# A change to a kernel

A Trainium2 kernel in raw Bass. Each change is traced through the code before it is run; then its result is given, and at the end why.

## The inputs

From the reference program:

~~~python
D_MODEL = 2048
BATCH = 1
SEQ = 256
DEPTH = 2
GRID_W = 64
A_HEAD_DIM = 128
A_WIDTH = D_MODEL // 2
A_HEADS = A_WIDTH // A_HEAD_DIM
HGRN_CHUNK = 64
B_WIDTH = D_MODEL // 2
B_GROUP_DIM = 128
B_GROUPS = B_WIDTH // B_GROUP_DIM
B_CHUNK = 128
IN0_COLS = 5 * A_WIDTH + 2 * B_WIDTH
MIX0_WIDTH = A_WIDTH + B_WIDTH
C_HEAD_DIM = 128
C_Q_HEADS = D_MODEL // C_HEAD_DIM
C_KV_HEADS = C_Q_HEADS // 4
C_GROUP = C_Q_HEADS // C_KV_HEADS
C_Q_BLOCK = 128
ROPE_THETA = 10000.0
IN1_COLS = (C_Q_HEADS + 2 * C_KV_HEADS) * C_HEAD_DIM
MIX1_WIDTH = C_Q_HEADS * C_HEAD_DIM
D_FF = 5632
CONV_W = 3
N_EVEN = (DEPTH + 1) // 2
N_ODD = DEPTH // 2
ALPHA = (2.0 * DEPTH) ** 0.25
BETA = (8.0 * DEPTH) ** -0.25
LN_EPS = 1e-5
RMS_EPS = 1e-6
DEPTH_2 = 1
D_RNN = 2048
RNN_BLOCKS = 16
RNN_BLOCK_W = D_RNN // RNN_BLOCKS
CONV_W_2 = 4
LRU_C = 8.0
HEAD_DIM = 128
HEADS_PER_GROUP = 8
DILATED_GROUPS = ((128, 1), (512, 4), (2048, 16))
N_GROUPS = len(DILATED_GROUPS)
ATTN_BLOCK = 128
def setup_inputs(seed=0):
    out = dict(first_inputs(seed))
    for name, value in second_inputs(seed + 1).items():
        if name != "x":
            out[name + "_2"] = value
    return out
def setup_inputs(seed=0):
    import zlib
    import numpy as np
    out = dict(_drawn_inputs(seed))
    spreads = {}
    factors = {'hgrn_lb_table': 4.589,
     'hgrn_norm_g': 8.0,
     'gmlp_ln_g': 8.0,
     'gmlp_ln_b': 8.0,
     'gmlp_bias': 8.0,
     'q_norm_g': 8.0,
     'k_norm_g': 8.0,
     'ffn_conv_b': 3.836,
     'b_rg_2': 8.0,
     'b_ig_2': 8.0,
     'ln_post_g_2': 3.938}
    for name, (base, spread) in spreads.items():
        noise = np.random.default_rng([zlib.crc32(name.encode()), seed]).standard_normal(out[name].shape)
        drawn = base * np.exp(spread * noise) if base else spread * noise
        out[name] = __import__('jax').numpy.asarray(drawn.astype(out[name].dtype))
    for name, factor in factors.items():
        out[name] = (out[name] * factor).astype(out[name].dtype)
    return out
~~~

## The kernel

This version passes the check below. Parts that the changes do not touch are left out, as marked.

~~~python
import math
from contextlib import ExitStack
import numpy as np
import concourse.bass as bass
from concourse import mybir
from concourse.alu_op_type import AluOpType as ALU
F32 = mybir.dt.float32
F32R = mybir.dt.float32r
I32 = mybir.dt.int32
ACT = mybir.ActivationFunctionType
AX = mybir.AxisListType.X
P = 128
T = 256
# ... lines 14 to 18 left out
HT = 1024 // P
CK, CF = 4, 4
CHUNK = CK * CF * P
NRAW, NHI = 4, 3
# ... lines 23 to 34 left out
TASK0, CHUNK0, NTASK, NCHUNK_OF = {}, {}, {}, {}
# ... lines 36 to 40 left out
NCHUNKS = _c
# ... lines 42 to 52 left out
FEEDS = {"mix0_out": ("up0", 0), "down0": ("attn_in", 1), "attn_out": ("up1", 2), "down1": ("rnn_in", 3)}
FED_BY = {nxt: (name, occ) for name, (nxt, occ) in FEEDS.items()}
PARS = [("hgrn_lb_table", 3 * HT), ("hgrn_norm_g", HT),
# ... lines 56 to 59 left out
PAR0, _c = {}, 0
for _name, _n in PARS:
    PAR0[_name] = _c
    _c += _n
NPAR = _c
ROWS = ["ln1_g0", "ln1_b0", "ln2_g0", "ln2_b0", "ln1_g1", "ln1_b1", "ln2_g1", "ln2_b1", "ln_pre", "ln_post"]
CONS = [("ident", P), ("seg_start", T), ("fw_mask", 4 * P), ("bw_mask", 4 * P),
# ... lines 67 to 69 left out
CON0, _c = {}, 0
for _name, _n in CONS:
    CON0[_name] = _c
    _c += _n
NCON = _c
def program(nc, d):
    ctx = ExitStack()
    with ctx:
        base = (nc.sbuf_base + 63) // 64 * 64
        at = [base]
        def place(name, shape, dt=F32, offset=None):
            size = 4 * int(np.prod(shape[1:]))
# ... lines 82 to 84 left out
            return nc.alloc_sbuf_tensor_at(name, shape, dt, offset=offset)
        raw0 = at[0]
        raw = place("w_raw", [P, NRAW, CHUNK])
        wlo = place("w_lo", [P, NRAW, CHUNK], F32R, raw0)
        whi = place("w_hi", [P, NHI, CHUNK], F32R)
# ... lines 90 to 98 left out
        par = place("par", [P, NPAR])
        ident = place("ident", [P, P])
        ones = place("ones", [P, P])
        eps = place("eps", [P, 8])
        lbs = place("lower_bound", [P, 4 * HT])
# ... lines 104 to 109 left out
        def over(start, pieces):
            out, o = [], start
            for shape in pieces:
                names[0] += 1
                out.append(place(f"over{names[0]}", shape, F32, o))
                o += (4 * int(np.prod(shape[1:])) + 31) // 32 * 32
            return out, o
        acc = ctx.enter_context(nc.psum_tensor("acc", [P, 8, 2 * T], F32))
        (gpad, vpad, gconv, vconv), end = over(W0, [[P, 4, T + 2], [P, 4, T + 2], [P, 4, T], [P, 4, T]])
        assert end <= W0 + WSIZE
        (_, etmp), end = over(W0, [[P, 5 * T], [P, 4, T]])
# ... lines 121 to 130 left out
        (pre_squares,), _ = over(U0, [[P, 2, DM]])
        (last_squares,), _ = over(U0 + 4 * 32 * T, [[P, 2, DM]])
        (y_tok,), _ = over(U0 + 4 * 48 * T, [[P, 2, DM]])
        (post_row,), _ = over(U0 + 4 * 80 * T, [[P, DM]])
        def sem(name):
            return ctx.enter_context(nc.semaphore(name))
# ... lines 137 to 142 stand in the diff
        x_landed = [sem("x_landed%d" % q) for q in range(4)]
        par_landed = sem("par_landed")
        con_landed = sem("con_landed")
        consts_ready = sem("consts_ready")
        lb_exp = sem("lb_exp")
        lb_max = sem("lb_max")
        x_hi = sem("x_hi")
        z_landed = sem("z_landed")
        rows_landed = sem("rows_landed")
        pre_landed = sem("pre_landed")
        post_landed = sem("post_landed")
        block_done = sem("block_done")
        ln_var = sem("ln_var")
        ln_std = sem("ln_std")
        ln_shift = sem("ln_shift")
        tok_norm = sem("tok_norm")
        x_tok = sem("x_tok")
        turned = sem("turned")
        z_norm = sem("z_norm")
        squares = sem("squares")
        out_ready = sem("out_ready")
        out_stored = sem("out_stored")
        block = ctx.enter_context(nc.Block())
        on = [name for name, _, _ in STAGES]
        def col(name, i=0, n=1):
            return par[:, bass.ds(PAR0[name] + i, n)]
# ... lines 169 to 174 left out
        def cast_chunk(act, n):
            act.wait_ge(raw_landed[n % NRAW], 16 * (n // NRAW + 1))
            if n >= NHI:
                act.wait_ge(chunk_used, n - NHI + 1)
            act.activation(whi[:, n % NHI, :], raw[:, n % NRAW, :], ACT.Copy).then_inc(weights_hi, 1)
        def split_chunk(dve, n):
# ... lines 181 to 186 stand in the diff
            for i in range(NTASK[name] // 2):
                for t in range(per):
                    for c in range(1, nch):
# ... lines 190 to 199 stand in the diff
                                piece(eng, n + 3)
                            if not (last or evicts) and after_task:
                                after_task(i, t, TASK0[name] + i * per + t, n)
        def multiply(pe, name, moving, ready=None, extra=None, banks_read=None, before_k=None, by_token=()):
            per, nch = 2, NCHUNK_OF[name]
            for i in range(NTASK[name] // 2):
                for t in range(per):
                    pe.wait_ge(acc_free, TASK0[name] + i * per + t + 1)
                    if banks_read:
                        banks_read(i, t)
                    for c in range(nch):
                        n = CHUNK0[name] + i * (per * nch) + t * nch + c
                        if extra:
# ... lines 213 to 223 stand in the diff
                        first = before_k and isinstance(i, int) and (i, t) == (0, 0)
                        if first and c == nch - 1:
                            for kk in range(CK):
                                before_k(CK * c + kk)
                        for f, kk in places:
# ... lines 229 to 234 stand in the diff
                            if k == 0:
                                nc.tensor.matmul(*both, start=True, stop=False)
                                last = nc.tensor.matmul(*rest, start=False, stop=False)
                            else:
                                nc.tensor.matmul(*rest, start=False, stop=False)
                                last = nc.tensor.matmul(*both, start=False,
                                                        stop=(k == CK * nch - 1))
                        last.then_inc(chunk_used, 1)
        def token_chunk(c, n, bank0, nch):
            for kk in range(CK):
                k = CK * c + kk
                at0 = kk * CF * P
                hi, lo = whi[:, n % NHI, at0:at0 + CF * P], wlo[:, n % NRAW, at0:at0 + CF * P]
                for b in range(2):
                    dst = acc[:, bank0 + b, :]
                    x_hi_b, x_lo_b = (xhl[:, k, x0 + b * P:x0 + (b + 1) * P] for x0 in (0, T))
                    nc.tensor.matmul(dst, x_hi_b, hi, start=(k == 0), stop=False)
                    nc.tensor.matmul(dst, x_hi_b, lo, start=False, stop=False)
                    last = nc.tensor.matmul(dst, x_lo_b, hi, start=False, stop=(k == CK * nch - 1))
            return last
        def multiply_by_token(pe, name, moving, ready=None, banks_read=None):
            per, nch = 2, NCHUNK_OF[name]
            for i in range(NTASK[name] // 2):
                for t in range(per):
# ... lines 259 to 265 stand in the diff
                        pe.wait_ge(weights_split, n + 1)
                        if c < nch - 1:
                            places = [(b, kk) for kk in range(CK) for b in range(2)]
# ... lines 269 to 285 stand in the diff
            return hid[:, k, a:b]
        def ready_from(name):
            def ready(pe, c):
                pe.wait_ge(moving_ready, READY0[name] + c + 1)
            return ready
        def halves(bank):
            return acc[:, bank, :].rearrange("p (h n) -> p n h", h=2)
        def read_out(dst, bank):
            return nc.vector.tensor_reduce(dst, halves(bank), AX, ALU.add)
        def dve_store(first_tile):
            def after(i, t, task, n):
                nc.vector.wait_ge(chunk_used, n + 1)
                for f in range(CF):
# ... lines 299 to 301 left out
        def keep_clock(pe, n):
            for _ in range(n):
# ... lines 304 to 306 left out
        def lo_part(dve, q, src, count, dst=None):
            dst = xhl[:, 4 * q:4 * q + 4, :] if dst is None else dst
            dve.wait_ge(x_hi, count)
            nc.vector.tensor_tensor(dst[:, :, T:2 * T], src, dst[:, :, 0:T].bitcast(F32), ALU.subtract)\
                .then_inc(moving_ready, 1)
        def hi_part(act, q, src, dst=None):
            dst = xhl[:, 4 * q:4 * q + 4, :] if dst is None else dst
            nc.scalar.activation(dst[:, :, 0:T], src, ACT.Copy).then_inc(x_hi, 1)
        def wait_block(eng, name, q, b, n):
            if b == 0:
                eng.wait_ge(block_done, BLOCK0[name] + q + 1)
            else:
                eng.wait_ge(chunk_used, n + 1)
        def part(b, at0, n):
            return z[:, b, at0:at0 + n]
        def affine(dve, b, at0, n):
            zp = part(b, at0, n)
            dve.scalar_tensor_tensor(zp, zp, moments[:, b, 0:1], row_g[:, at0:at0 + n], ALU.subtract, ALU.mult)
            dve.drain()
            return dve.scalar_tensor_tensor(zp, zp, rst[:, b:b + 1], row_b[:, at0:at0 + n], ALU.mult, ALU.add)
        def group_cols(g):
            return GROUPS[g][0] * P, GROUPS[g][1] * P
        def group_affine(dve, nxt, g, b):
            at0, n = group_cols(g)
            if nxt == "rnn_in":
                o = dve.scalar_tensor_tensor(u_tok[:, b, at0:at0 + n], part(b, at0, n), rst[:, b:b + 1],
                                             pre_row[:, at0:at0 + n], ALU.mult, ALU.mult)
            elif g < 2:
                o = affine(dve, b, at0, n)
            else:
                zp = part(b, at0, n)
                dve.wait_ge(tok_norm, 6 * FED_BY[nxt][1] + 2 * (g - 2) + b + 1)
                dve.tensor_tensor(zp, zp, row_g[:, at0:at0 + n], ALU.mult)
                dve.drain()
                o = dve.tensor_tensor(zp, zp, row_b[:, at0:at0 + n], ALU.add)
            if b:
                o.then_inc(x_tok, 1)
        def group_norm(act, occ, g, b):
            zp = part(b, *group_cols(g))
            act.wait_ge(ln_shift, 2 * occ + b + 1)
# ... lines 347 to 354 left out
        def dve_store_half(hf):
            by_feature = dve_store(dil_tile(0, 0) if hf == 0 else None)
            def after(i, t, task, n):
# ... lines 358 to 361 left out
                dve.wait_ge(chunk_used, n + 1)
                first = dil_tile(hf, 2 * i + t)
                if (i, t) in V_BY_TOKEN:
                    for b in range(2):
                        o = dve.tensor_copy(flat(tiles(first + 2 * b, 2)), acc[:, 4 * t + b, :])
                else:
                    for f in range(CF):
# ... lines 369 to 371 left out
        def dve_residual(name):
            occ = FEEDS[name][1]
            def after(i, t, task, n):
# ... lines 375 to 377 left out
                for b in range(2):
# ... lines 379 to 381 left out
                    if b:
                        o.then_inc(acc_free, 1)
                    dve.drain()
                    dve.bn_stats(stats[:, b, q, :], zp)
# ... lines 386 to 394 stand in the diff
                        else:
                            dve_shift(dve, b)
                            group_affine(dve, FEEDS[name][0], 0, b)
            return after
# ... lines 399 to 403 left out
        def pair_lo(dve, nxt, j):
            dve.wait_ge(x_hi, READY0[nxt] + j + 1)
            dst = xhl[:, 2 * j:2 * j + 2, :]
            dve.tensor_tensor(dst[:, :, T:2 * T], pair_ps(j), dst[:, :, 0:T].bitcast(F32), ALU.subtract)               .then_inc(moving_ready, 1)
        def pair_hi(act, nxt, j):
            act.wait_ge(turned, NPAIR * FED_BY[nxt][1] + j + 1)
            act.activation(xhl[:, 2 * j:2 * j + 2, 0:T], pair_ps(j), ACT.Copy).then_inc(x_hi, 1)
        def group_turn(pe, nxt, g):
            src = u_tok if nxt == "rnn_in" else z
            k0, n = GROUPS[g]
            pe.wait_ge(x_tok, NGROUP * FED_BY[nxt][1] + g + 1)
            for k in range(k0, k0 + n):
                for b in range(2):
                    o = pe.transpose(acc[:, 4 + k // 2 % 4, (k % 2) * T + b * P:(k % 2) * T + (b + 1) * P],
                                     src[:, b, k * P:(k + 1) * P], ident[:])
                if k % 2:
                    o.then_inc(turned, 1)
        def turn_before(pe, nxt):
            def before_k(k):
                if k in TURN_BEFORE:
                    group_turn(pe, nxt, TURN_BEFORE[k])
                if k % 2 == 0:
                    pe.wait_ge(moving_ready, READY0[nxt] + k // 2 + 1)
            return before_k
        def norm_pe(pe, nxt):
            keep_clock(pe, 16)
            group_turn(pe, nxt, 0)
        def norm_dve(dve, name):
            nxt = FEEDS[name][0]
            if name == "down1":
# ... lines 434 to 437 left out
                group_affine(dve, nxt, 0, 0)
                group_affine(dve, nxt, 0, 1)
            group_affine(dve, nxt, 1, 0)
            pair_lo(dve, nxt, 0)
            group_affine(dve, nxt, 1, 1)
# ... lines 443 to 448 stand in the diff
                group_affine(dve, nxt, 3, b)
            split_chunk(dve, CHUNK0[nxt] + 2)
        def norm_act(act, name):
            nxt, occ = FEEDS[name]
            def root(b):
# ... lines 454 to 459 stand in the diff
                    for q in range(4):
                        act.wait_ge(z_norm, 4 * b + q + 1)
                        act.activation(pre_squares[:, b, 512 * q:512 * q + 512], part(b, 512 * q, 512), ACT.Square,
                                       accum_out=parts[:, b, q:q + 1]).then_inc(squares, 1)
# ... lines 464 to 466 left out
            if norms:
                group_norm(act, occ, 2, 0)
            pair_hi(act, nxt, 0)
            if norms:
                for g, b in ((2, 1), (3, 0), (3, 1)):
                    group_norm(act, occ, g, b)
            pair_hi(act, nxt, 1)
            if norms:
                for b in range(2):
                    group_norm(act, occ, 4, b)
            for j in (2, 3):
                pair_hi(act, nxt, j)
            cast_chunk(act, CHUNK0[nxt] + 2)
        def first_act(name, between):
            def run(i, t, c):
                if isinstance(i, int) and (i, t) == (0, 0) and c < 3:
                    for j in (2 * c + 2, 2 * c + 3):
                        pair_hi(nc.scalar, name, j)
                    if name == "rnn_in" and c == 1:
                        nc.scalar.dma_start(w_gates[:], d["w_gates"]).then_inc(ru["con"], 16)
                    if name == "attn_in" and c == 1:
                        for dst, cn, n in ((cos1, "rope1_cos", T), (sin1, "rope1_sin", T)):
                            nc.scalar.dma_start(dst[:], d["con"][:, CON0[cn]:CON0[cn] + n]).then_inc(at_["con"], 16)
# ... lines 490 to 510 left out
        def load_row(act, dst, row, landed):
            act.dma_start(dst, d["rows"][row:row + 1, :].partition_broadcast(P)).then_inc(landed, 16)
        def tail_act(name):
            occ = FEEDS[name][1]
            def run(i, t, c):
                act = nc.scalar
                if (i, t, c) == (0, 1, 1):
                    if name.startswith("down"):
                        act.wait_ge(hid_ready, (int(name[4]) + 1) * FG + 1)
                    load_row(act, row_g[:], 2 * occ, rows_landed)
                    load_row(act, row_b[:], 2 * occ + 1, rows_landed)
                if name == "down1" and (i, t, c) == (1, 1, 9):
                    act.wait_ge(chunk_used, CHUNK0[name] + 3 * NCHUNK_OF[name] + 8)
# ... lines 524 to 527 left out
        gate_conv = sem("gate_conv")
        val_conv = sem("val_conv")
        gate_silu = sem("gate_silu")
        hid_ready = sem("hid_ready")
        def conv(layer, pad, out, i, val, tiles):
            dve = nc.vector
            w0 = PAR0["ffn_conv_w"] + layer * 3 * 2 * FT + val * FT
            b0 = PAR0["ffn_conv_b"] + layer * 2 * FT + val * FT
            def c(first, f):
                return par[:, bass.ds(first + i * 4 + f, 1)]
# ... lines 538 to 546 left out
        def dve_pad(i, t, task, n):
            nc.vector.wait_ge(chunk_used, n + 1)
            for f in range(CF):
# ... lines 550 to 578 left out
        def pool_hidden(layer):
            pool = nc.gpsimd
            for i in loop(pool, FG):
# ... lines 582 to 587 left out
                pool.tensor_tensor(hid[:, bass.ds(i * 4, 4), T:2 * T], vconv[:],
                                   hid[:, bass.ds(i * 4, 4), 0:T].bitcast(F32), ALU.subtract)\
# ... lines 590 to 594 left out
        F0, V0, I0, UU0, Q0, G0, K0, L0 = 0, 2 * HT, 3 * HT, 4 * HT, 5 * HT, 6 * HT, 7 * HT, 9 * HT
        VT0, IT0, QT0, GT0 = V0 // 4, I0 // 4, Q0 // 4, G0 // 4
        (qmid, prob, state, decay, bwm), end = over(
            X0, [[P, 2, 4, T], [P, 2, 8, P], [P, 2, 4 * 3, P], [P, 2 * HT, NSEG], [P, 4, P]])
        assert end <= X0 + 4 * MT * 2 * T
        osq = u[:, V0:V0 + HT, :]
        (_, seg1, fwm), end = over(W0, [[P, 2 * T + 3 * T + 8 * T], [P, T], [P, 4, P]])
        assert end <= W0 + WSIZE
        (_, gm_bias, gm_ws), _ = over(W0, [[P, 5 * T], [P, HT * P], [P, HT, P]])
        (gm_row_g, gm_row_b), end = over(U0 + 4 * Q0 * T, [[P, HT * P], [P, HT * P]])
# ... lines 605 to 610 left out
        hg = {n: sem("hg_" + n) for n in (
            "sig", "gate", "key", "log", "diff", "exp", "klast", "kmid", "ktok_ps", "ktok",
            "silu", "masks", "zeroed", "qdiff", "qexp", "qmid", "cumexp", "qcum", "kv_ps", "state", "score_ps", "prob",
            "out_ps", "out", "sq", "ms_ps", "rn", "done")}
        gm = {n: sem("gm_" + n) for n in ("rows", "var", "std", "norm", "con", "out_ps", "done")}
        def pcol(name, off=0):
            return par[:, PAR0[name] + off:PAR0[name] + off + 1]
        def flat(x):
            return x.rearrange("p a n -> p (a n)")
        def utile(first, n, i):
            return u[:, bass.ds(i * n + first, n), :]
        def tiles(first, n=4):
            return u[:, first:first + n, :]
        def segs(t3):
            return t3.rearrange("p a (s c) -> p (a s) c", c=SEG)
        def seg_point(t3, point):
            n = t3.shape[1] * NSEG
            return segs(t3)[:, :, point:point + 1].to_broadcast([P, n, SEG])
        POINTS = ((SEG // 2 - 1, SEG - 1), (SEG // 2, 0))
# ... lines 630 to 636 stand in the diff
                act.wait_ge(acc_free, j + 3)
                act.activation(tiles(F0 + 4 * j), tiles(F0 + 4 * j), ACT.Sigmoid).then_inc(hg["sig"], 1)
            if c == 1 and task == 2:
                for dst, row in ((gm_row_g, "gmlp_ln_g"), (gm_row_b, "gmlp_ln_b")):
                    act.dma_start(dst[:], d[row].partition_broadcast(P)).then_inc(gm["rows"], 16)
# ... lines 642 to 644 left out
            if c == 2 and 0 <= task - 3 < 4:
                k = task - 3
                act.wait_ge(hg["ktok_ps"], k + 1)
                for b in range(2):
                    o = act.activation(flat(tiles(L0 + 4 * k + 2 * b, 2)), acc[:, b0 + b, :], ACT.Copy)
# ... lines 650 to 653 left out
            if c == 3 and 0 <= task - 2 < 4:
                k = task - 2
                act.wait_ge(hg["diff"], k + 1)
                act.activation(tiles(L0 + 4 * k), tiles(L0 + 4 * k), ACT.Exp)
# ... lines 658 to 660 left out
            if c == 1 and task == 8:
                act.wait_ge(hg["kmid"], 4)
                act.dma_start(gm_ws[:], d["gmlp_ws"]).then_inc(gm["con"], 16)
                act.dma_start(gm_bias[:], d["gmlp_bias"].partition_broadcast(P)).then_inc(gm["con"], 16)
            if c == 1 and GT0 <= j < GT0 + 2:
                act.wait_ge(acc_free, j + 3)
                act.activation(tiles(4 * j), tiles(4 * j), ACT.Silu).then_inc(hg["silu"], 1)
# ... lines 668 to 673 stand in the diff
                dve.tensor_tensor(row(0), row(1), row(2), ALU.add)
                dve.drain()
                dve.tensor_tensor(row(0), row(0), row(3), ALU.add)
                dve.drain()
                dve.reciprocal(row(0), row(0))
                dve.drain()
                dve.tensor_tensor(row(0), row(0), row(1), ALU.mult)
                dve.drain()
                dve.tensor_scalar(row(1), row(0), -1.0, 1.0, ALU.mult, ALU.add)
# ... lines 683 to 688 stand in the diff
                dve.drain()
                f = tiles(F0 + 4 * k)
                dve.tensor_tensor(segs(tiles(L0 + 4 * k)), seg_point(f, POINTS[k // 2][1]), segs(f), ALU.subtract)
            if c == 2 and 0 <= j < 4:
                dve.wait_ge(hg["sig"], j + 1)
                for m in range(4 * j, 4 * j + 4):
                    h = m % HT
                    o = dve.tensor_scalar(u[:, F0 + m, :], u[:, F0 + m, :], lbs[:, HT + h:HT + h + 1],
                                          lbs[:, h:h + 1], ALU.mult, ALU.add)
                o.then_inc(hg["gate"], 1)
            if c == 2 and 0 <= k < 4:
# ... lines 700 to 702 left out
                dve.tensor_tensor(segs(etmp[:]), seg_point(f, POINTS[k // 2][0]), segs(f), ALU.subtract)\
# ... lines 704 to 709 left out
            if c in (2, 3) and task == 6:
# ... lines 711 to 717 left out
                dve.scalar_tensor_tensor(vb, vb, moments[:, b, 0:1], gm_row_g[:], ALU.subtract, ALU.mult)
# ... lines 719 to 722 left out
            if c in (1, 2) and task == 11:
                if c == 1:
                    dve.wait_ge(gm["con"], 32)
# ... lines 726 to 732 left out
                for b in banks:
                    o = dve.tensor_tensor(flat(tiles(UU0 + 2 * b, 2)), flat(tiles(UU0 + 2 * b, 2)),
                                          acc[:, b0 + b, :], ALU.mult)
                if c == 2:
                    o.then_inc(gm["done"], 1)
        def dve_store_in(i, t, task, n):
# ... lines 739 to 742 left out
            dve.wait_ge(chunk_used, n + 1)
# ... lines 744 to 751 left out
        def hgrn_in_pool(pool):
            for task in range(1, 6):
# ... lines 754 to 758 left out
                if 0 <= k < 4:
                    pool.drain()
                    pool.wait_ge(hg["exp"], k + 1)
                    pool.tensor_tensor(tiles(L0 + 4 * k), tiles(L0 + 4 * k), tiles(K0 + 4 * k), ALU.mult)\
# ... lines 763 to 766 left out
        def hgrn_in_pe(i, t, c):
            pe, task, b0 = nc.tensor, 2 * i + t, 4 * (1 - t)
            k = task - 3
            if c == 2 and 0 <= k < 4:
                pe.wait_ge(acc_free, task + 2)
                if k == 0:
                    pe.wait_ge(con_landed, 48)
# ... lines 774 to 780 left out
            if c == 1 and task == 11:
                pe.wait_ge(acc_free, task + 2)
                pe.wait_ge(gm["con"], 32)
                pe.wait_ge(gm["norm"], 1)
                for m in range(HT):
                    for n in range(2):
                        dst = acc[:, b0 + m // 2, (m % 2) * T + n * P:(m % 2) * T + (n + 1) * P]
                        o = pe.matmul(dst, v_block(n)[:, m * P:(m + 1) * P], gm_ws[:, m, :], start=True, stop=True)
                o.then_inc(gm["out_ps"], 1)
        def hgrn_in_read(i, t):
# ... lines 791 to 793 left out
            if task == 12:
                pe.wait_ge(gm["done"], 1)
# ... lines 796 to 803 left out
        def hgrn_act(act):
            act.wait_ge(acc_free, TASK0["mix0_out"] + 2)
            act.dma_start(flat(bwm[:]), d["con"][:, CON0["bw_mask"]:CON0["bw_mask"] + 4 * P]).then_inc(hg["masks"], 16)
# ... lines 807 to 830 left out
            act.wait_ge(hg["done"], 1)
            hi_part(act, 0, tiles(Q0))
        def hgrn_dve(dve):
# ... lines 834 to 875 left out
            for b in range(2):
# ... lines 877 to 882 left out
                dve.tensor_tensor(tiles(Q0 + 4 * b), tiles(Q0 + 4 * b), tiles(G0 + 4 * b), ALU.mult)\
                   .then_inc(hg["done"], 1)
            lo_part(dve, 0, tiles(Q0), READY0["mix0_out"] + 3)
        def hgrn_take(dve, g):
            dve.wait_ge(hg["qcum"], g + 1)
            dve.wait_ge(hg["out_ps"], g + 1)
            dve.tensor_copy(flat(tiles(Q0 + 2 * g, 2)), acc[:, 7 * (g % 2), :]).then_inc(hg["out"], 1)
        def hgrn_pool(pool):
            hgrn_in_pool(pool)
            pool.wait_ge(chunk_used, CHUNK0["mix0_out"])
# ... lines 893 to 899 left out
        def hgrn_pe(pe):
# ... lines 901 to 920 left out
            for g in range(NG):
# ... lines 922 to 930 left out
                for hh in range(2):
                    o0, bank = hh * T, 7 * (g % 2)
# ... lines 933 to 956 left out
        at_ = {n: sem("at_" + n) for n in (
# ... lines 958 to 972 left out
        def flat(x):
            return x.rearrange("p a n -> p (a n)")
# ... lines 975 to 996 left out
        def norm_turn_dve(i, t, c):
# ... lines 998 to 1004 left out
            elif c == 3:
                dve.drain()
                dve.wait_ge(at_["con"], 32)
# ... lines 1008 to 1029 left out
        def attn_act(act):
# ... lines 1031 to 1035 left out
            for n in range(NUNIT + 1):
# ... lines 1037 to 1045 left out
                if n:
# ... lines 1047 to 1052 left out
                    act.activation(xhl[:, 2 * m:2 * m + 2, 0:T],
                                   acc[:, 6 + m % 2, :].rearrange("p (h n) -> p h n", h=2), ACT.Copy)\
                       .then_inc(x_hi if m % 2 else at_["hi"], 1)
        def attn_dve(dve):
            for n in range(NUNIT + 2):
# ... lines 1058 to 1075 left out
                if n >= 2:
# ... lines 1077 to 1079 left out
                    else:
                        dve.wait_ge(at_["hi"], m // 2 + 1)
                    dst = xhl[:, 2 * m:2 * m + 2, :]
                    o = dve.tensor_tensor(dst[:, :, T:2 * T], acc[:, 6 + m % 2, :].rearrange("p (h n) -> p h n", h=2),
                                          dst[:, :, 0:T].bitcast(F32), ALU.subtract)
                    o.then_inc(moving_ready if m % 2 else at_["lo"], 1)
        def attn_pool(pool):
            pool.wait_ge(at_["con"], 32)
# ... lines 1088 to 1090 left out
        def attn_pe(pe):
# ... lines 1092 to 1108 left out
            for n in range(NUNIT):
# ... lines 1110 to 1120 left out
                if n >= 2:
                    if n % 2:
                        pe.wait_ge(moving_ready, READY0["attn_out"] + n // 2)
                    else:
                        pe.wait_ge(at_["lo"], n // 2)
# ... lines 1126 to 1134 left out
        ru = {n: sem("ru_" + n) for n in ("con", "abs", "e", "cols", "conv", "ps", "sig", "tanh", "bsq",
                                          "sqrt", "silu", "done")}
        NSP, TMP = 0, MT
        def rnn_act(i, t, c):
# ... lines 1139 to 1148 left out
            if c == 1 and 0 <= q < 4:
                act.wait_ge(ru["ps"], q + 1)
                for f in range(4):
                    m, bank = 4 * q + f, 4 * (1 - t) + f
# ... lines 1153 to 1165 left out
            if c == 2 and task == 5:
                for dst, cn, n in ((cos2[:], "rope2_cos", T), (sin2[:], "rope2_sin", T), (mask0[:], "dil_mask0", 3 * P),
                                   (mask1[:], "dil_mask1", 3 * T)):
                    act.dma_start(dst, d["con"][:, CON0[cn]:CON0[cn] + n]).then_inc(dl["con"], 16)
# ... lines 1170 to 1202 left out
        def rnn_dve(i, t, c):
# ... lines 1204 to 1243 left out
            for q in {6: (0, 1), 7: (2,), 8: (3,)}.get(task, ()):
                if c == 3:
                    dve.drain()
                    dve.wait_ge(ru["silu"], q + 1)
                    dve.tensor_tensor(four(UX0, q), four(R0, q), four(UG0, q), ALU.mult).then_inc(ru["done"], 1)
        def rnn_pe(i, t, c):
            pe, q = nc.tensor, 2 * i + t - 2
            if c == 1 and 0 <= q < 4:
                if q == 0:
                    pe.wait_ge(ru["con"], 16)
# ... lines 1254 to 1285 left out
        dl = {n: sem("dl_" + n) for n in ("con", "swap", "cos", "turned", "score_ps", "max", "exp", "prob",
                                          "ptok_ps", "ptok", "out_ps", "out", "silu", "gated")}
        DIL_DURING = ("half1", "gates")
        def dil_act(hf, i, t, c):
# ... lines 1290 to 1295 left out
            if c == 3 and w < 4:
                bank = 4 * (1 - t)
# ... lines 1298 to 1306 left out
        def dil_dve(hf, i, t, c):
            dve, w, bank = nc.vector, 2 * i + t, 4 * (1 - t)
            n = 4 * hf + w
            if c == 1 and 1 <= w <= 4:
                dve.wait_ge(dl["out_ps"], n)
                dve.tensor_copy(u[:, OD + n - 1, :], acc[:, bank + 3, 0:T]).then_inc(dl["out"], 1)
# ... lines 1313 to 1336 left out
        def dil_pe(hf):
            def extra(i, t, c):
                pe, w, bank = nc.tensor, 2 * i + t, 4 * (1 - t)
# ... lines 1340 to 1377 left out
        def dil_pool(hf):
            def run(pool):
                pool.wait_ge(dl["con"], 64)
# ... lines 1381 to 1423 left out
        gates_sig = sem("gates_sig")
        merged = sem("merged")
# ... lines 1426 to 1444 left out
        def rnn_split_act(i, t, c):
            if i == 0:
                if t == 0:
                    nc.scalar.wait_ge(chunk_used, CHUNK0["dil_out"])
# ... lines 1449 to 1454 left out
        def dve_gated(which):
            def after(i, t, task, n):
                dve, q = nc.vector, 2 * i + t
                dve.drain()
                dve.wait_ge(chunk_used, n + 1)
                dve.wait_ge(gates_sig, q + (1 if which else 5))
                for f in range(CF):
# ... lines 1462 to 1509 left out
                zp = part(b, 512 * q, 512)
                dve.scalar_tensor_tensor(zp, y_tok[:, b, 512 * q:512 * q + 512], rst[:, b:b + 1], zp,
                                         ALU.mult, ALU.add).then_inc(out_ready, 1)
        FIRST_TILE = {"mix0_in": 0, "attn_in": 0, "rnn_in": 0, "half0": D0, "half1": D0 - 16, "gates": GR}
# ... lines 1514 to 1521 stand in the diff
                    sp.dma_start(raw[:, s, :], wd[bass.ds(i * NRAW + s, 1)].squeeze(0)).then_inc(raw_landed[s], 16)
            for b in range(2):
                for q in range(4):
                    sp.wait_ge(out_ready, 4 * b + q + 1)
                    sp.dma_start(d["out"][:, b, 512 * q:512 * q + 512], part(b, 512 * q, 512)).then_inc(out_stored, 16)
            sp.wait_ge(out_stored, 128)
        @block.gpsimd
        def _(pool):
# ... lines 1530 to 1533 left out
                    hgrn_pool(pool)
                elif name == "attn_in":
                    attn_pool(pool)
                elif name.startswith("half"):
                    dil_pool(int(name[4]))(pool)
# ... lines 1539 to 1559 stand in the diff
                    def tail_between(i, t, c):
                        if name == "mix0_out" and (i, t, c) == (0, 0, 1):
                            act.wait_ge(hg["done"], 2)
                            hi_part(act, 1, tiles(Q0 + 4))
                        tail(i, t, c)
                    drive(act, name, cast_chunk, None, between=tail_between, hold=True)
                    norm_act(act, name)
                elif name.startswith("up"):
                    drive(act, name, cast_chunk, act_silu(int(name[2])), between=first_act(name, None))
                elif name == "gates":
                    drive(act, name, cast_chunk, None, between=gates_act)
                    gates_act(4, 0, 1)
                elif name == "dil_out":
                    drive(act, name, cast_chunk, None, between=rnn_split_act)
                    load_row(act, post_row[:], 9, post_landed)
                elif name == "rnn_out":
                    drive(act, name, cast_chunk, None, between=merge_act)
                    merge_act(2, 0, 1)
                elif name == "last_out":
                    drive(act, name, cast_chunk, act_last)
                elif name == "mix0_in":
                    drive(act, name, cast_chunk, None, between=hgrn_in_act)
                elif name == "attn_in":
                    drive(act, name, cast_chunk, None, between=first_act(name, norm_turn_act))
                elif name == "rnn_in":
                    drive(act, name, cast_chunk, None, between=first_act(name, rnn_act))
                elif name == "half0":
                    drive(act, name, cast_chunk, None, between=turn_act(0))
                elif name == "half1":
# ... lines 1589 to 1592 left out
                    drive(act, name, cast_chunk, None, between=half1_act)
                else:
                    drive(act, name, cast_chunk, None)
# ... lines 1596 to 1601 left out
        @block.vector
        def _(dve):
            dve.memset(ones[:], 1.0)
            dve.memset(eps[:, 0:1], LN_EPS)
            dve.memset(eps[:, 1:2], RMS_EPS).then_inc(acc_free, 2)
# ... lines 1607 to 1626 stand in the diff
                        if name.startswith("down") and (i, t, c) == (0, 0, 1):
                            last_value(FG - 1, 1, range(2))
                            last_value(FG - 1, 2, range(2, 4))
                        if name == "mix0_out" and (i, t, c) == (0, 0, 1):
                            lo_part(dve, 1, tiles(Q0 + 4), READY0[name] + 4)
                    drive(dve, name, split_chunk, dve_residual(name), between=residual_between, hold=True)
                    norm_dve(dve, name)
                elif name.startswith("up"):
                    between, value = dve_conv(int(name[2]))
                    drive(dve, name, split_chunk, dve_pad, between=first_dve(name, between))
                    last_value = value
                elif name == "gates":
                    drive(dve, name, split_chunk, dve_store(FIRST_TILE[name]), between=gates_dve)
                elif name == "dil_out":
                    drive(dve, name, split_chunk, dve_gated(0), between=rnn_split_dve)
                elif name == "rnn_out":
                    drive(dve, name, split_chunk, dve_gated(1), between=merge_dve)
                    merge_dve(2, 0, 2)
# ... lines 1645 to 1651 stand in the diff
                elif name == "rnn_in":
                    drive(dve, name, split_chunk, dve_store(FIRST_TILE[name]), between=first_dve(name, rnn_dve))
                elif name == "half0":
                    drive(dve, name, split_chunk, dve_store_half(0), between=turn_dve(0))
                elif name == "half1":
# ... lines 1657 to 1660 left out
                    drive(dve, name, split_chunk, dve_store_half(1), between=half1_dve)
                else:
                    drive(dve, name, split_chunk, dve_store(FIRST_TILE[name]))
# ... lines 1664 to 1667 left out
                elif name == "rnn_in":
                    rnn_dve(4, 0, 3)
                    dve.wait_ge(dl["con"], 64)
        @block.tensor
        def _(pe):
            for name in on:
# ... lines 1674 to 1679 left out
                elif name == "mix0_out":
                    multiply_by_token(pe, name, lambda k, a, b: xhl[:, (k + HT) % MT, a:b], ready_from(name),
# ... lines 1682 to 1706 left out
def constants():
    out = np.zeros((P, NCON), np.float32)
    p, t = np.arange(P), np.arange(T)
    def put(name, a):
        a = np.asarray(a, np.float32).reshape(P, -1)
        out[:, CON0[name]:CON0[name] + a.shape[1]] = a
    put("ident", np.eye(P))
    put("seg_start", np.tile((t % SEG != 0), (P, 1)))
    same = p[:, None] // SEG == p[None, :] // SEG
    put("fw_mask", np.tile(same & (p[:, None] <= p[None, :]), (1, 4)))
# ... lines 1717 to 1743 left out
def kernel(**inputs):
# ... lines 1745 to 1764 left out
    par = np.concatenate([a[name].reshape(-1, P) for name, _ in PARS])
# ... lines 1766 to 1787 left out
~~~

## The check

Each version is built for the chip and then run in the instruction-level simulator with its race detector on. The run must end, and the outputs must be finite and agree with the reference within bounds. A version can fail by a data race, a semaphore race, a deadlock, NaN or inf, wrong values, a read of memory that it has not written, or a refusal by the build. The simulator fills memory that was never written with NaN and refuses most reads of bytes that still belong to an earlier tile.

## Change 1, to the kernel above

~~~diff
--- before.py
+++ after.py
@@ -137,6 +137,9 @@
         raw_landed = [sem("raw_landed%d" % j) for j in range(NRAW)]
         weights_hi = sem("weights_hi")
         weights_split = sem("weights_split")
+        half_landed = sem("half_landed")
+        half_hi = sem("half_hi")
+        half_split = sem("half_split")
         chunk_used = sem("chunk_used")
         acc_free = sem("acc_free")
         moving_ready = sem("moving_ready")
@@ -181,6 +184,19 @@
             dve.wait_ge(weights_hi, n + 1)
             dve.tensor_tensor(wlo[:, n % NRAW, :], raw[:, n % NRAW, :], whi[:, n % NHI, :].bitcast(F32),
                               ALU.subtract).then_inc(weights_split, 1)
+        def half_of(n, h):
+            at0 = h * (CHUNK // 2)
+            return [w[:, n % depth, at0:at0 + CHUNK // 2] for w, depth in ((raw, NRAW), (whi, NHI), (wlo, NRAW))]
+        def cast_halves(act, n):
+            for h, landed, done in ((0, half_landed, half_hi), (1, raw_landed[n], weights_hi)):
+                src, hi, _ = half_of(n, h)
+                act.wait_ge(landed, 16 if h else 16 * n + 16)
+                act.activation(hi, src, ACT.Copy).then_inc(done, 1)
+        def split_halves(dve, n):
+            for h, landed, done in ((0, half_hi, half_split), (1, weights_hi, weights_split)):
+                src, hi, lo = half_of(n, h)
+                dve.wait_ge(landed, n + 1)
+                dve.tensor_tensor(lo, src, hi.bitcast(F32), ALU.subtract).then_inc(done, 1)
         def drive(eng, name, piece, after_task, between=None, hold=False):
             per, nch = 2, NCHUNK_OF[name]
             evicts = eng is nc.vector
@@ -190,10 +206,10 @@
                         n = CHUNK0[name] + i * (per * nch) + t * nch + c
                         if between:
                             between(i, t, c)
-                        if n + 2 < NCHUNKS:
+                        last = t == 1 and i == NTASK[name] // 2 - 1
+                        if not (last and hold and c == nch - 1) and n + 2 < NCHUNKS:
                             piece(eng, n + 2)
                         if c == nch - 1:
-                            last = t == 1 and i == NTASK[name] // 2 - 1
                             if (last or evicts) and after_task:
                                 after_task(i, t, TASK0[name] + i * per + t, n)
                             if not (last and hold) and n + 3 < NCHUNKS:
@@ -213,11 +229,13 @@
                             extra(i, t, c)
                         if t == 0 and ready:
                             ready(pe, c)
-                        pe.wait_ge(weights_split, n + 1)
+                        pe.wait_ge(half_split if n < 2 else weights_split, n + 1)
                         if isinstance(i, int) and (i, t) in by_token:
                             token_chunk(c, n, 4 * t, nch).then_inc(chunk_used, 1)
                             continue
-                        if c < nch - 1:
+                        if n < 2:
+                            places = [(2 * h + f, kk) for h in range(2) for kk in range(CK) for f in range(2)]
+                        elif c < nch - 1:
                             places = [(f, kk) for kk in range(CK) for f in range(CF)]
                         else:
                             places = [(f, kk) for f in range(CF) for kk in range(CK)]
@@ -229,6 +247,8 @@
                             bank, k = 4 * t + f, CK * c + kk
                             if first and c < nch - 1 and f == 0:
                                 before_k(k)
+                            if n < 2 and (f, kk) == (2, 0):
+                                pe.wait_ge(weights_split, n + 1)
                             w0 = (f * CK + kk) * P
                             both = (acc[:, bank, :], whi[:, n % NHI, w0:w0 + P], moving(k, 0, 2 * T))
                             rest = (acc[:, bank, 0:T], wlo[:, n % NRAW, w0:w0 + P], moving(k, 0, T))
@@ -259,7 +279,8 @@
                     pe.wait_ge(acc_free, TASK0[name] + i * per + t + 1)
                     if banks_read:
                         banks_read(i, t)
-                    for c in range(nch):
+                    last = t == 1 and i == NTASK[name] // 2 - 1
+                    for c in range(nch - 2 if last else nch):
                         n = CHUNK0[name] + i * (per * nch) + t * nch + c
                         if t == 0 and ready:
                             ready(pe, c)
@@ -269,17 +290,28 @@
                         else:
                             places = [(b, kk) for b in range(2) for kk in range(CK)]
                         for b, kk in places:
-                            bank, k = 4 * t + b, CK * c + kk
-                            at0 = kk * CF * P
-                            w_hi, w_lo = whi[:, n % NHI, at0:at0 + CF * P], wlo[:, n % NRAW, at0:at0 + CF * P]
-                            x_hi_b, x_lo_b = (moving(k, x0 + b * P, x0 + (b + 1) * P) for x0 in (0, T))
-                            nc.tensor.matmul(acc[:, bank, :], x_hi_b, w_hi, start=(k == 0), stop=False)
-                            nc.tensor.matmul(acc[:, bank, :], x_hi_b, w_lo, start=False, stop=False)
-                            last = nc.tensor.matmul(acc[:, bank, :], x_lo_b, w_hi, start=False,
-                                                    stop=(k == CK * nch - 1))
-                            if k == CK * nch - 1 and b == 0:
-                                last.then_inc(block_done, 1)
-                        last.then_inc(chunk_used, 1)
+                            o = token_products(moving, n, b, 4 * t + b, kk, CK * c + kk, nch)
+                        o.then_inc(chunk_used, 1)
+                    if last:
+                        for b in range(2):
+                            for c in (nch - 2, nch - 1):
+                                n = CHUNK0[name] + i * (per * nch) + t * nch + c
+                                if b == 0:
+                                    pe.wait_ge(weights_split, n + 1)
+                                for kk in range(CK):
+                                    o = token_products(moving, n, b, 4 * t + b, kk, CK * c + kk, nch)
+                                if b == 1:
+                                    o.then_inc(chunk_used, 1)
+        def token_products(moving, n, b, bank, kk, k, nch):
+            at0 = kk * CF * P
+            w_hi, w_lo = whi[:, n % NHI, at0:at0 + CF * P], wlo[:, n % NRAW, at0:at0 + CF * P]
+            x_hi_b, x_lo_b = (moving(k, x0 + b * P, x0 + (b + 1) * P) for x0 in (0, T))
+            nc.tensor.matmul(acc[:, bank, :], x_hi_b, w_hi, start=(k == 0), stop=False)
+            nc.tensor.matmul(acc[:, bank, :], x_hi_b, w_lo, start=False, stop=False)
+            o = nc.tensor.matmul(acc[:, bank, :], x_lo_b, w_hi, start=False, stop=(k == CK * nch - 1))
+            if k == CK * nch - 1 and b == 0:
+                o.then_inc(block_done, 1)
+            return o
         def x_moving(k, a, b):
             return xhl[:, k, a:b]
         def hid_moving(k, a, b):
@@ -386,9 +418,8 @@
                     if q == 3:
                         dve.drain()
                         dve.bn_aggr(moments[:, b, :], stats[:, b].rearrange("p q s -> p (q s)")).then_inc(ln_var, 1)
-                if q == 3:
-                    dve.wait_ge(rows_landed, 16 * (2 * occ + 2))
-                    for b in range(2):
+                        if b == 0:
+                            dve.wait_ge(rows_landed, 16 * (2 * occ + 2))
                         dve_rstd(dve, 2 * occ + b + 1, b)
                         if name == "down1":
                             dve_pre_affine(dve, b)
@@ -443,6 +474,7 @@
             group_affine(dve, nxt, 2, 0)
             pair_lo(dve, nxt, 1)
             group_affine(dve, nxt, 2, 1)
+            split_chunk(dve, CHUNK0[nxt] + 1)
             for j in (2, 3):
                 pair_lo(dve, nxt, j)
             for b in range(2):
@@ -454,6 +486,7 @@
                 act.wait_ge(ln_var, 2 * occ + b + 1)
                 act.activation(std[:, b:b + 1], moments[:, b, 1:2], ACT.Sqrt, bias=eps[:, 0:1]).then_inc(ln_std, 1)
             root(0)
+            cast_chunk(act, CHUNK0[nxt] + 1)
             root(1)
             if name == "down1":
                 for b in range(2):
@@ -630,7 +663,8 @@
         def hgrn_in_act(i, t, c):
             act, task, b0 = nc.scalar, 2 * i + t, 4 * (1 - t)
             j = task - 1
-            if c == 1 and task == 0:
+            if c == 3 and task == 0:
+                act.wait_ge(par_landed, 16)
                 act.wait_ge(lb_max, 1)
                 act.activation(lbs[:, HT:4 * HT], lbs[:, HT:4 * HT], ACT.Exp).then_inc(lb_exp, 1)
             if c == 1 and 0 <= j < 4:
@@ -668,6 +702,17 @@
         def hgrn_in_dve(i, t, c):
             dve, task, b0 = nc.vector, 2 * i + t, 4 * (1 - t)
             j, k = task - 1, task - 2
+            if c == 2 and task == 0:
+                dve.wait_ge(par_landed, 16)
+                tab = lambda r: par[:, PAR0["hgrn_lb_table"] + r * HT:PAR0["hgrn_lb_table"] + (r + 1) * HT]
+                row = lambda r: lbs[:, r * HT:(r + 1) * HT]
+                dve.tensor_tensor(row(0), tab(0), tab(1), ALU.max)
+                dve.drain()
+                dve.tensor_tensor(row(0), row(0), tab(2), ALU.max)
+                dve.drain()
+                for r in range(3):
+                    o = dve.tensor_tensor(row(r + 1), tab(r), row(0), ALU.subtract)
+                o.then_inc(lb_max, 1)
             if c == 1 and task == 1:
                 row = lambda r: lbs[:, r * HT:(r + 1) * HT]
                 dve.wait_ge(lb_exp, 1)
@@ -683,6 +728,8 @@
                 dve.drain()
             if c == 1 and 0 <= k < 4:
                 way = slice(None) if k < 2 else slice(None, None, -1)
+                if k == 0:
+                    dve.wait_ge(con_landed, 48)
                 dve.wait_ge(hg["log"], k + 1)
                 for m in range(4 * k, 4 * k + 4):
                     dve.tensor_tensor_scan(u[:, F0 + m, way], seg1[:], u[:, F0 + m, way], 0.0, ALU.mult, ALU.add)
@@ -1514,8 +1561,16 @@
         @block.sync
         def _(sp):
             wd = d["weights"]
-            for n in range(NRAW):
-                sp.dma_start(raw[:, n, :], wd[n]).then_inc(raw_landed[n], 16)
+            for q in range(NRAW):
+                sp.dma_start(tiles(L0 + 4 * q), d["x"][:, 4 * q:4 * q + 4, :]).then_inc(x_landed[q], 16)
+                if q < 2:
+                    for h, landed in enumerate((half_landed, raw_landed[q])):
+                        sp.dma_start(half_of(q, h)[0], wd[q][:, h * (CHUNK // 2):(h + 1) * (CHUNK // 2)]).then_inc(landed, 16)
+                else:
+                    sp.dma_start(raw[:, q, :], wd[q]).then_inc(raw_landed[q], 16)
+            sp.dma_start(par[:], d["par"]).then_inc(par_landed, 16)
+            for dst, cn, n in ((ident[:], "ident", P), (seg1[:], "seg_start", T), (flat(fwm[:]), "fw_mask", 4 * P)):
+                sp.dma_start(dst, d["con"][:, CON0[cn]:CON0[cn] + n]).then_inc(con_landed, 16)
             with sp.Fori(1, NCHUNKS // NRAW) as i:
                 for s in range(NRAW):
                     sp.wait_ge(chunk_used, i * NRAW + s - (NRAW - 1))
@@ -1539,21 +1594,12 @@
         @block.scalar
         def _(act):
             for q in range(4):
-                act.dma_start(tiles(L0 + 4 * q), d["x"][:, 4 * q:4 * q + 4, :]).then_inc(x_landed[q], 16)
-            act.dma_start(par[:], d["par"]).then_inc(par_landed, 16)
-            def con(dst, name, n, s):
-                dst = dst if len(dst.shape) == 2 else flat(dst)
-                act.dma_start(dst, d["con"][:, CON0[name]:CON0[name] + n]).then_inc(s, 16)
-            for dst, name, n in ((ident[:], "ident", P), (seg1[:], "seg_start", T), (fwm[:], "fw_mask", 4 * P)):
-                con(dst, name, n, con_landed)
-            for q in range(4):
                 act.wait_ge(x_landed[q], 16)
                 hi_part(act, q, tiles(L0 + 4 * q))
-                if q == 0:
-                    cast_chunk(act, 0)
-            for n in (1, 2):
-                cast_chunk(act, n)
-            act.wait_ge(par_landed, 16)
+                if q < 2:
+                    cast_halves(act, q)
+                if q == 2:
+                    cast_chunk(act, 2)
             for name in on:
                 if name in FEEDS:
                     tail = tail_act(name)
@@ -1607,20 +1653,10 @@
             dve.memset(eps[:, 2:3], 0.0).then_inc(hid_ready, 1)
             for q in range(4):
                 lo_part(dve, q, tiles(L0 + 4 * q), q + 1)
-                if q == 0:
-                    split_chunk(dve, 0)
-            for n in (1, 2):
-                split_chunk(dve, n)
-            dve.wait_ge(par_landed, 16)
-            tab = lambda r: par[:, PAR0["hgrn_lb_table"] + r * HT:PAR0["hgrn_lb_table"] + (r + 1) * HT]
-            row = lambda r: lbs[:, r * HT:(r + 1) * HT]
-            dve.tensor_tensor(row(0), tab(0), tab(1), ALU.max)
-            dve.drain()
-            dve.tensor_tensor(row(0), row(0), tab(2), ALU.max)
-            dve.drain()
-            for r in range(3):
-                o = dve.tensor_tensor(row(r + 1), tab(r), row(0), ALU.subtract)
-            o.then_inc(lb_max, 1)
+                if q < 2:
+                    split_halves(dve, q)
+                if q == 2:
+                    split_chunk(dve, 2)
             for name in on:
                 if name in FEEDS:
                     def residual_between(i, t, c):
@@ -1645,7 +1681,6 @@
                 elif name == "last_out":
                     drive(dve, name, split_chunk, dve_last)
                 elif name == "mix0_in":
-                    dve.wait_ge(con_landed, 48)
                     drive(dve, name, split_chunk, dve_store_in, between=hgrn_in_dve)
                 elif name == "attn_in":
                     drive(dve, name, split_chunk, dve_store(FIRST_TILE[name]), between=first_dve(name, norm_turn_dve))
~~~

### Trace

1. Hunks in order.
 - New semaphores `half_landed`, `half_hi`, `half_split`.
 - `half_of`, `cast_halves`, `split_halves`: half-chunk views of raw, whi, wlo.
 - `drive`: with `hold`, the last chunk's `piece(n + 2)` is skipped.
 - `multiply`: chunks 0 and 1 wait on `half_split`, run f 0,1 and then f 2,3 behind `weights_split`.
 - `multiply_by_token`: the last task runs its last two chunks block by block; `token_products` holds the three matmuls.
 - `dve_residual`: rstd of block b moves inside the b loop.
 - `norm_dve` and `norm_act`: split and cast of `CHUNK0[nxt] + 1` appear here.
 - `hgrn_in_act`, `hgrn_in_dve`: lower-bound table work and the par/con waits move in.
 - `sync`: x, half chunks, par and con DMAs are issued on sp.
 - `scalar`, `vector`: preludes reduced.

2. `half_of` bounds. CHUNK = 4*4*128 = 2048 columns, so halves are 0:1024 and 1024:2048. In `multiply`, `w0 = (f * CK + kk) * P`: f=0,1 reach column 7*128+128 = 1024, and f=2,3 start at 1024. `places` gives 2*0+{0,1} over kk 0..3, then 2,3. The second wait fires at `(f, kk) == (2, 0)`, the first place of half 1. All 16 places are visited, and k=0 still starts each bank. The halves match the reads.

3. Does the half DMA signal the right half? sp issues, for q=0, `sp.dma_start(half_of(0, 0)[0], ...)` with `.then_inc(half_landed, 16)`, then half 1 on raw_landed[0]. For q=1 it issues x piece 1, then `half_of(1, 0)[0]` again with `.then_inc(half_landed, 16)`, then half 1 on raw_landed[1]. No sp wait lies between the two increments of `half_landed`.
 The reader is `act.wait_ge(landed, 16 if h else 16 * n + 16)`. With h=0, n=0 this is `half_landed >= 16`; with n=1 it is 32.
 Question: can 16 be reached without chunk 0's first half having landed? Both DMAs are in flight together on one semaphore. By the Trainium skill's DMA page, each participating engine posts its own +1 when its share lands, engines finish independently, and completion is not FIFO per issuing engine. Fifteen +1s from chunk 0's half and one from chunk 1's half make 16, with one engine's share of chunk 0 still in flight. The page names exactly this hazard for two in-flight DMAs on one semaphore and asks for one semaphore per in-flight slot.
 Does anything hold the second DMA back until ACT has passed its wait? The only sp waits printed come in the later `Fori`, `sp.wait_ge(chunk_used, ...)`. None stands between. ACT waits `x_landed[0]` first, which concerns other bytes. So the wait for 16 can be met by different increments.

4. The other shared DMA counts, for comparison. `con_landed`: three DMAs, and its waits are 48, the whole total. `x_landed[q]` and `raw_landed[s]`: one per slot, and the refill of a slot waits for `chunk_used`. `par_landed`: one DMA, wait 16. These are sound; only `half_landed` is waited on part-way through two outstanding increments. The n=1 wait at 32 is a total and sound.

5. Compute counts for halves. ACT does half_hi 1, weights_hi 1, half_hi 2, weights_hi 2, then chunk 2 gives weights_hi 3. DVE waits `n + 1` on each, and increments half_split to 1, 2 and weights_split to 1, 2, 3. `cast_chunk(act, 2)` has n < NHI, so no chunk_used wait. PE's `half_split >= 1` and `>= 2` have one producer in order. These close.

6. Drive skip. `for c in range(1, nch)`; at the held last chunk n = CHUNK0[nxt]-1, the skipped piece is n+2 = CHUNK0[nxt]+1. `norm_act` casts `CHUNK0[nxt] + 1` after `root(0)` and `norm_dve` splits it before pair_lo 2. Then both do +2. Order is kept as 0, 1, 2 on both engines, so the counts remain aligned.

7. Deadlock at the last two token chunks? PE waits `weights_split` for nch-2 and nch-1. The cast of the last chunk (n = CHUNK0[nxt]-1) needs chunk_used n-2, that is chunk nch-3 finished, outside the reordered pair. The cast of CHUNK0[nxt] runs at c = nch-2 and needs chunk_used CHUNK0[nxt]-2, again through nch-3. The cast of CHUNK0[nxt]+1 needs CHUNK0[nxt]-1 uses, posted at the b=1 pass, which waits on nothing from ACT after that. DVE meets `block_done` for b=0, then rstd for b=0 needs ACT's `root(0)`, which precedes that cast. `root(1)` follows the cast; DVE's b=1 wait on chunk_used n+1 is met by PE alone. No cycle.

8. PSUM: during PE's b=1 pass the bank is 4t+1 = 5, while DVE reads bank 4 after `block_done`. Different banks, no collision. `block_done` sits on the last matmul of b=0 at k = CK*nch-1, after both chunks' b=0 products. Closes.

9. Lower-bound move. DVE at task 0, c=2 waits par and posts lb_max; ACT at task 0, c=3 waits it and posts lb_exp; DVE at task 1, c=1 waits lb_exp. The order is acyclic, and drains separate each dependent pair on row(0). ACT's three-row Exp follows the last subtract's increment; earlier subtracts precede it in DVE's strict FIFO.

10. con wait: `seg1` is read at k=0 (task 2, c=1) after `dve.wait_ge(con_landed, 48)`, which stands before the scan. PE's own wait of 48 is printed. Body lines of some pool readers are left out and do not bear on step 3.

11. Weighing. The only fault found is `half_landed`: increments by 16 from two unordered DMAs against a wait of 16. It is met at the first weight cast, before any later step, and does not depend on values. The raw read behind it would also be unordered, but the semaphore itself is what a race check objects to first. The forecast is a semaphore race.

Verdict before the run: it fails with a semaphore race (chance of passing: 7 in 100).

### Result

The version failed with a semaphore race.

~~~text
SemaphoreRace: Activation (I-357) waits for semaphore $106 half_landed >= 16, which can be met by SP (I-117) (incremented it to 16) and also by SP (I-120) (incremented it to 32): on hardware the wait may pass after either.
~~~

## Trying a fix

Step 3 of the trace found this fault. The message's SP (I-117) and SP (I-120) are the first-half transfers of chunks 0 and 1, and Activation (I-357) is `cast_halves` at n = 0, waiting for 16. A repair must give each first half its own semaphore.

~~~diff
--- before.py
+++ after.py
@@ -138,5 +138,5 @@
         weights_hi = sem("weights_hi")
         weights_split = sem("weights_split")
-        half_landed = sem("half_landed")
+        half_landed = [sem("half_landed%d" % j) for j in range(2)]
         half_hi = sem("half_hi")
         half_split = sem("half_split")
@@ -189,7 +189,7 @@
             return [w[:, n % depth, at0:at0 + CHUNK // 2] for w, depth in ((raw, NRAW), (whi, NHI), (wlo, NRAW))]
         def cast_halves(act, n):
-            for h, landed, done in ((0, half_landed, half_hi), (1, raw_landed[n], weights_hi)):
+            for h, landed, done in ((0, half_landed[n], half_hi), (1, raw_landed[n], weights_hi)):
                 src, hi, _ = half_of(n, h)
-                act.wait_ge(landed, 16 if h else 16 * n + 16)
+                act.wait_ge(landed, 16)
                 act.activation(hi, src, ACT.Copy).then_inc(done, 1)
         def split_halves(dve, n):
@@ -1565,5 +1565,5 @@
                 sp.dma_start(tiles(L0 + 4 * q), d["x"][:, 4 * q:4 * q + 4, :]).then_inc(x_landed[q], 16)
                 if q < 2:
-                    for h, landed in enumerate((half_landed, raw_landed[q])):
+                    for h, landed in enumerate((half_landed[q], raw_landed[q])):
                         sp.dma_start(half_of(q, h)[0], wd[q][:, h * (CHUNK // 2):(h + 1) * (CHUNK // 2)]).then_inc(landed, 16)
                 else:
~~~

Each first half now has one semaphore that receives a single increment of 16, so a wait for 16 can be met only by its own transfer. The second halves keep `raw_landed[n]`, whose next increment in the `Fori` follows `chunk_used` and so follows the cast. The patch costs one more semaphore and adds no wait, hence no new cycle. The remaining risk is a fault in the moved table work or the reordered last task that this early race hid. Chance of passing: 85 in 100.

The patched version passed the check.

The pass confirms that a semaphore for each first half closes the fault, and no fault hidden behind it appeared; the patched version was not run on a chip. The patch cures it: the halves still load in flight together, no wait is added, and one more semaphore is spent. The moved table work and the reordered last task passed only along with the rest, so no run tested either alone. The sentence "A repair must give each first half its own semaphore" is too strict: a wait for 32 at n = 0, or an `sp` wait for 16 on `half_landed` between the two first-half DMAs, would also close the fault, at the price of a later cast or a later load.

## Why change 1 failed

The rule is the Trainium skill's, on its page "DMA: Bandwidth & Descriptors": the engines of a DMA finish independently and each adds its own share, so two DMAs in flight on one semaphore can fill each other's count. On a chip, ACT could then cast part of a half that has not landed, and wrong weights would follow. Before the change each of the first four chunks was loaded whole on its own `raw_landed[n]`.

The trace in hindsight. The forecast was right, and step 3 decided it; step 4 rightly set `con_landed` apart, whose waits take the whole total. One detail of step 3 is false: the printed `sp` waits are not only in the `Fori`, since `sp.wait_ge(out_ready, 4 * b + q + 1)` and `sp.wait_ge(out_stored, 128)` follow it. All of them come after both half DMAs, so its finding stands. Step 7 has one false count: "needs chunk_used n-2, that is chunk nch-3 finished". A count of n-2 covers indices 0 to n-3, so for the last chunk it means nch-4 finished. Its next count, for `CHUNK0[nxt]`, does reach nch-3, and the finding of no cycle stands. The failing run settles only the `half_landed` wait; the patched version keeps the other hunks, and its pass agrees with steps 5 to 9 in the simulator. Step 10 left some reader bodies open, as they are not printed.

To carry over. When a load is split into pieces, count the DMAs in flight on each completion semaphore: a wait for less than their total can be met by the wrong pieces, even on one queue, and a semaphore per piece or a wait between issues cures that.
